# Transformer trunk with windowed attention, chunked recurrence and feed-forward layers

A Trainium2 kernel in Tile, and a series of changes to it. Each change is traced through the code, then its result is given.

`run` walks `L` layers over 1024 channels and 512 tokens, kept as eight [128, 512] fp32 blocks. Activations and weights are split into a high and a low float32r part, and `mm3` accumulates three matmuls per K tile in PSUM. `attention` builds rotated `kT` and `qT`, then `attend` runs scores, softmax and output for each block of 128 queries as a generator whose stages interleave with those of the next block. `rwkv_group` handles two head pairs at a time and gets its per-chunk inverses, assembled from 32x32 blocks, from `rwkv_inverse`; results pass through DRAM tiles such as `atd` and `yrd`. Tiles of one tag share a fixed number of slots, and the semaphores that order engines and DMAs are generated from the recorded reads and writes of every tile.

## The inputs

The reference program's inputs, by name, type and shape:

~~~text
x: float32 [1, 512, 1024]
p: float32 [2, 1, 512, 256]
positions: int32 [1, 512]
norm_mix_pre: float32 [2, 1024]
w_in: float32 [2, 1024, 6944]
att_sinks: float32 [2, 16]
w_o_att: float32 [2, 1024, 1024]
rw_mu: float32 [2, 3360]
rw_w0: float32 [2, 1024]
rw_w2: float32 [2, 64, 1024]
rw_a0: float32 [2, 1024]
rw_a2: float32 [2, 64, 1024]
rw_g2: float32 [2, 160, 1024]
rw_k_k: float32 [2, 1024]
rw_k_a: float32 [2, 1024]
rw_r_k: float32 [2, 16, 64]
rw_gn_w: float32 [2, 1024]
rw_gn_b: float32 [2, 1024]
w_o_rw: float32 [2, 1024, 1024]
w_out: float32 [2, 1024, 1024]
norm_mix_post: float32 [2, 1024]
norm_ffn_pre: float32 [2, 1024]
w_up: float32 [2, 1024, 5632]
conv_w: float32 [2, 3, 5632]
conv_b: float32 [2, 5632]
w_down: float32 [2, 2816, 1024]
norm_ffn_post: float32 [2, 1024]
w_ple: float32 [2, 256, 1024]
w_ple_gate: float32 [2, 1024, 1024]
norm_ple: float32 [2, 1024]
~~~

## The kernel

This version passes the check below. Parts that the changes do not touch are left out, as marked.

~~~python
from contextlib import ExitStack
import numpy as np
import concourse.bass as bass
import concourse.tile as tile
from concourse import mybir
from concourse._compat import with_exitstack
from concourse.masks import make_identity
F32 = mybir.dt.float32
F32R = mybir.dt.float32r
I32 = mybir.dt.int32
AF = mybir.ActivationFunctionType
ALU = mybir.AluOpType
AX = mybir.AxisListType
PSUM = bass.MemoryType.PSUM
DRAM = bass.MemoryType.DRAM
P = 128
T = 512
DM = 1024
KT = DM // P
C = 64
NC = T // C
NB = T // P
TH = T // 2
PRIO = 3000
HALVES = (slice(0, TH), slice(TH, T))
FF = 2816
FT = FF // P
NORM_EPS = 1e-6
GN_EPS = 64e-5
DECAY = float(np.exp(-0.5))
NEG = -1e30
RSQRT_SEED = 1597463007.0
V_NAMES = [
# ... lines 34 to 38 left out
V_OFF = {}
# ... lines 40 to 43 left out
NV = _o
class Ctx:
    pass
class Trunk:
    def __init__(self, ctx, tc, a, out, L, dbg):
# ... lines 49 to 54 left out
        self.const = ctx.enter_context(tc.tile_pool(name="const", bufs=1))
        self.wpool = ctx.enter_context(tc.tile_pool(name="wpool", bufs=1))
        self.small = ctx.enter_context(tc.tile_pool(name="small", bufs=4))
        self.sp = ctx.enter_context(tc.tile_pool(name="spool", bufs=1))
        self.psm = ctx.enter_context(tc.tile_pool(name="psm", bufs=1, space=PSUM))
        self.pst = ctx.enter_context(tc.tile_pool(name="pst", bufs=2, space=PSUM))
        self.pss = ctx.enter_context(tc.tile_pool(name="pss", bufs=3, space=PSUM))
        self.dram = ctx.enter_context(tc.tile_pool(name="dram", bufs=1, space=DRAM))
        const = self.const
        self.ident = const.tile([P, P], F32, name="ident")
        make_identity(nc, self.ident)
        self.ones1 = const.tile([P, 1], F32, name="ones1")
        nc.vector.memset(self.ones1, 1.0)
    def constants(self):
        nc, const, ident = self.nc, self.const, self.ident
        self.blockones = const.tile([P, P], F32, name="blockones")
# ... lines 71 to 73 left out
        self.ind2 = const.tile([P, 2], F32, name="ind2")
# ... lines 75 to 77 left out
        self.smask = const.tile([P, T], F32, name="smask")
        nc.gpsimd.memset(self.smask, 1.0)
        nc.gpsimd.memset(self.smask.rearrange("p (c t) -> p c t", t=C)[:, :, 0:1], 0.0)
        self.amask = const.tile([P, P], F32, name="amask")
        nc.gpsimd.memset(self.amask, 1.0)
        for hf in range(2):
            av = self.amask[hf * 64:(hf + 1) * 64, :].rearrange("p (x t) -> p x t", x=2)
            for x, base in ((0, -1), (1, 0)):
                nc.gpsimd.affine_select(out=av[:, x], in_=av[:, x], pattern=[[1, 64]], base=base,
                                        channel_multiplier=-1, compare_op=ALU.is_ge, fill=0.0)
        self.ST = [const.tile([P, 2, 2, 64], F32, name=f"ST{i}") for i in range(2)]
        for t_ in self.ST:
            nc.gpsimd.memset(t_, 0.0)
    def att_constants(self, ap):
        nc = self.nc
        self.tmask = ap.tile([P, 2 * P], F32, name="tmask")
        nc.gpsimd.memset(self.tmask, 0.0)
        nc.gpsimd.affine_select(out=self.tmask, in_=self.tmask, pattern=[[-1, 2 * P]], base=P,
                                channel_multiplier=1, compare_op=ALU.is_ge, fill=NEG)
        nc.gpsimd.affine_select(out=self.tmask, in_=self.tmask, pattern=[[1, 2 * P]], base=-1,
                                channel_multiplier=-1, compare_op=ALU.is_ge, fill=NEG)
    def dump(self, name, ap, idx=None):
        if name in self.dbg:
            self.nc.sync.dma_start(self.dbg[name] if idx is None else self.dbg[name][idx], ap)
    def PM(self, cls="m"):
        if cls == "x":
            self.nx = (self.nx + 1) % 3
            cls = "mmf"[self.nx]
        return self.psm.tile([P, T], F32, name="p" + cls, tag="p" + cls, bufs={"m": 2, "f": 1}[cls])
    def PT(self, name="tp"):
        return self.pst.tile([P, T], F32, name=name, tag="tp")
    def PS(self, name="sc"):
        return self.pss.tile([P, T], F32, name=name, tag="sc")
    def dma(self, out, in_):
        return self.nc.sync.dma_start(out=out, in_=in_)
    def act(self, out, in_, func=AF.Copy, **kw):
        return self.nc.scalar.activation(out=out, in_=in_, func=func, **kw)
    def tt(self, out, in0, in1, op):
        return self.nc.vector.tensor_tensor(out=out, in0=in0, in1=in1, op=op)
    def ts(self, out, in0, s1, s2=None, op0=ALU.mult, op1=ALU.add):
        return self.nc.vector.tensor_scalar(out=out, in0=in0, scalar1=s1, scalar2=s2, op0=op0, **({} if s2 is None else {"op1": op1}))
    def stt(self, out, in0, s, in1, op0, op1):
        return self.nc.vector.scalar_tensor_tensor(out=out, in0=in0, scalar=s, in1=in1, op0=op0, op1=op1)
    def load_w(self, src, kn, width=P, cls="m", low=None):
        if cls == "x":
            self.nw = (self.nw + 1) % 2
            cls = "mf"[self.nw]
        nb = {"m": (2, 3, 3), "f": (1, 2, 2)}[cls]
        w = self.wpool.tile([P, kn, width], F32, name="w", tag="w" + cls, bufs=nb[0])
        self.dma(w, src)
        wh = self.wpool.tile([P, kn, width], F32R, name="wh", tag="wh" + cls, bufs=nb[1])
        self.act(wh, w)
        if low is not None:
            for lw in low:
                self.lo_eng.tensor_tensor(out=wh[lw], in0=w[lw], in1=wh[lw].bitcast(F32), op=ALU.subtract)
            kn = low[0][1].start
            if kn == 0:
                return wh, None
            w, wh_ = w[:, :kn], wh
            wh = wh[:, :kn]
        wl = self.wpool.tile([P, kn, width], F32R, name="wl", tag="wl" + cls, bufs=nb[2])
        self.lo_eng.tensor_tensor(out=wl, in0=w, in1=wh.bitcast(F32), op=ALU.subtract)
        return (wh if low is None else wh_), wl
    def raw_w(self, src, width, A):
        res = []
        n, k0 = src.shape[1], 0
        while k0 < n:
            kn = min(4, n - k0)
            w = A("raw").rearrange("p (k x) -> p k x", k=4)[:, :kn, :width]
            self.last_raw = self.dma(w, src[:, k0:k0 + kn, :]).ins
            res.append(w)
            k0 += kn
        return res
    def split_raw(self, raws, A):
        res = []
        for w in raws:
            kn, width = w.shape[1:]
            wh, wl = (A(x, F32R).rearrange("p (k x) -> p k x", k=4)[:, :kn, :width] for x in ("kwh", "kwl"))
            self.act(wh, w)
            self.lo_eng.tensor_tensor(out=wl, in0=w, in1=wh.bitcast(F32), op=ALU.subtract)
            res += [(wh[:, k], wl[:, k]) for k in range(kn)]
        return res
    def load_wk(self, src, width=P):
        res = []
        n = src.shape[1]
        for k0 in range(0, n, 4):
            kn = min(4, n - k0)
            wh, wl = self.load_w(src[:, k0:k0 + kn, :], kn, width, self.cls)
            res += [(wh[:, k], wl[:, k]) for k in range(kn)]
        return res
    def proj_half(self, ps, ws, act, hs):
        n = len(act)
        for k in range(n):
            self.mm3(ps[:, hs], ws[k], tuple(x[:, hs] for x in act[k]), k == 0, k == n - 1)
    def lead(self, jobs, act, A):
        raws = [self.raw_w(src, width, A) for _, src, width in jobs]
        yield
        out = []
        for i, (key, src, width) in enumerate(jobs):
            ps = self.PS("lead") if i < 3 else self.PM("m")
            out.append((key, ps, width, self.split_raw(raws[i], A)))
            self.proj_half(ps[:width], out[-1][3], act, HALVES[0])
        yield
# ... lines 181 to 183 left out
        yield
    def split(self, src, hi, lo):
        self.act(hi, src)
        self.tt(lo, src, hi.bitcast(F32), ALU.subtract)
        return hi, lo
    def mm3(self, ps, lhs, rhs, start, stop):
        (wh, wl), (ah, al) = lhs, rhs
        mm = self.nc.tensor.matmul
        mm(ps, wh, ah, start=start, stop=False)
        mm(ps, wh, al, start=False, stop=False)
        mm(ps, wl, ah, start=False, stop=stop)
    def proj(self, src, act, width=P, cls=None, key=None):
        if key in self.pre:
            return self.pre.pop(key)
        cls = cls or self.cls
        ps = self.PM(cls)
        n, k0 = len(act), 0
        while k0 < n:
            kn = min(4, n - k0)
            wh, wl = self.load_w(src[:, k0:k0 + kn, :], kn, width, cls)
            for k in range(kn):
                self.mm3(ps[:width], (wh[:, k], wl[:, k]), act[k0 + k], k0 + k == 0, k0 + k == n - 1)
            k0 += kn
        return ps
    def rsqrt(self, v, shape, name):
        y = self.small.tile(shape, F32, name=name + "y")
        self.ts(y.bitcast(I32), v.bitcast(I32), -0.5, RSQRT_SEED)
        t = self.small.tile(shape, F32, name=name + "t")
        for _ in range(3):
            self.tt(t, y, y, ALU.mult)
            self.stt(t, t, -0.5, v, ALU.mult, ALU.mult)
            self.stt(y, t, 1.5, y, ALU.add, ALU.mult)
        return y
    def rstd_half(self, acc, eps, hs):
        nc = self.nc
        ps = self.PT("ssq")
        for b in range(2):
            nc.tensor.matmul(ps[:, b:b + 1], acc[:, hs.start + b * P:hs.start + (b + 1) * P], self.ones1, start=b == 0, stop=b == 1)
        v = self.small.tile([P, 2], F32, name="nv")
        self.ts(v, ps[:, 0:2], 1.0 / DM, eps)
        y = self.rsqrt(v, [P, 2], "nr")
        pb = self.PT("rstd")
        for b in range(2):
            nc.tensor.matmul(pb[:, b * P:(b + 1) * P], y[:, b:b + 1].broadcast_to([P, P]), self.ident, start=True, stop=True)
        return pb[:, 0:TH]
    def addsq(self, acc, src, hs, first, N, eng=None):
        if first:
            return self.act(acc[:, hs], src, AF.Square)
        q = N("sq")
        i = self.act(q[:, hs], src, AF.Square)
        (eng or self.nc.vector).tensor_tensor(out=acc[:, hs], in0=acc[:, hs], in1=q[:, hs], op=ALU.add)
        return i
    def pre_sq(self, xs, N, hs):
        acc = N("acc")
        for k in range(KT):
            i = self.addsq(acc, xs[k][:, hs], hs, k == 0, N)
        self.last_sq = i.ins
        return acc
    def pre_norm(self, xs, acc, g, N, hb, hs):
        rs = self.rstd_half(acc, NORM_EPS, hs)
        for k in range(KT):
            t = N("hn")
            self.stt(t[:, hs], xs[k][:, hs], g[:, k:k + 1], rs, ALU.mult, ALU.mult)
            hi, lo = (x[:, hs] for x in hb[k])
            self.last_hi = self.act(hi, t[:, hs]).ins
            self.tt(lo, t[:, hs], hi.bitcast(F32), ALU.subtract)
    def post_norm(self, ys, acc, g, eps, xs, hs):
        rs = self.rstd_half(acc, eps, hs)
        for k in range(KT):
            self.stt(ys[k][:, hs], ys[k][:, hs], g[:, k:k + 1], rs, ALU.mult, ALU.mult)
            self.nc.gpsimd.tensor_tensor(out=xs[k][:, hs], in0=xs[k][:, hs], in1=ys[k][:, hs], op=ALU.add)
    def dt(self, name, n=DM):
        return self.dram.tile([n, T], F32, name=name)
    @staticmethod
    def row(t, k):
        return t[k * P:(k + 1) * P, :]
    @staticmethod
    def alloc(pool, tag, bufs):
        def f(name, dt=F32):
            return pool.tile([P, T], dt, name=name, tag=tag, bufs=bufs)
        return f
    def load_vec(self, l):
        vec = self.const.tile([P, NV], F32, name="vec", bufs=1)
        self.dma(vec, self.a["vecs"][l])
        def vv(n):
            o, c = V_OFF[n]
            return vec[:, o:o + c]
        self.vv = vv
    def derived(self, n, s1, s2, name):
        t = self.const.tile([P, V_OFF[n][1]], F32, name=name, bufs=1)
        self.ts(t, self.vv(n), s1, s2)
        return t
    def shift(self, ps, n, col, t, parts=P):
        mu = self.vv("mu_" + n)[:parts, col:col + 1]
        self.act(t[:parts], ps[:parts], scale=self.om[n][:parts, col:col + 1])
        self.stt(t[:parts, 1:], ps[:parts, :T - 1], mu, t[:parts, 1:], ALU.mult, ALU.add)
        return t
    def trig(self, N, csd):
        nc = self.nc
        freq = self.const.tile([P, 2], F32, name="freq")
# ... lines 284 to 307 left out
    def lora(self, l, N, W):
# ... lines 309 to 333 left out
        for j in range(8):
            gw = self.load_w(a["w_g"][l, j], 2, low=((slice(64, 96), slice(1, 2)),))
            gp = self.PM()
            self.mm3(gp, (gw[0][:, 0], gw[1][:, 0]), sg[0], True, False)
            self.nc.tensor.matmul(gp, gw[0][0:96, 1], sg[1], start=False, stop=True)
            g = N("g")
            self.act(g, gp)
            self.dma(self.row(self.gd, j), g)
    def attention(self, l, ap, N, F):
        nc, a, h, small = self.nc, self.a, self.h, self.small
        Q, V, O = self.alloc(ap, "Q", 10), self.alloc(ap, "V", 2), self.alloc(ap, "O", 8)
        cosT, sinT = (self.alloc(ap, "cs", 2)(n) for n in ("cosT", "sinT"))
        self.dma(sinT, self.row(self.csd, 0))
        self.dma(cosT, self.row(self.csd, 1))
        def rope(ps, early=False):
            q, t = Q("q"), N("qs")
            if early:
                self.act(q, ps)
                ps = q
            for b in range(4):
                self.act(t[b * 32:b * 32 + 32], ps[(b ^ 1) * 32:(b ^ 1) * 32 + 32])
            self.tt(q, ps, cosT, ALU.mult)
            self.tt(t, t, sinT, ALU.mult)
            self.tt(q, q, t, ALU.add)
            return q
        kT = [rope(self.proj(a["w_k_att"][l, j], h, key="k%d" % j), True) for j in range(2)]
        vps = [self.PM() for _ in range(2)]
        for kq in range(4):
            wv = self.load_w(a["w_v_att"][l, :, kq * 2:(kq + 1) * 2, :], 2, 256)
            for tt in range(NB):
                o_ = vps[tt // 2][:, (tt % 2) * 256:(tt % 2 + 1) * 256]
                for k2 in range(2):
                    hh, hl = (x[:, tt * P:(tt + 1) * P] for x in h[kq * 2 + k2])
                    first = kq == 0 and k2 == 0 and tt % 2 == 0
                    last = kq == 3 and k2 == 1 and tt % 2 == 1
                    nc.tensor.matmul(o_, hh, wv[0][:, k2], start=first, stop=False)
                    nc.tensor.matmul(o_, hh, wv[1][:, k2], start=False, stop=False)
                    nc.tensor.matmul(o_, hl, wv[0][:, k2], start=False, stop=last)
        vt = [V("vt").rearrange("p (b x) -> p b x", b=2) for _ in range(2)]
        for i in range(2):
            self.act(vt[i], vps[i].rearrange("p (b x) -> p b x", b=2))
        qT = []
        self.atd = self.dt(f"atd{l}")
        sink = self.vv("sink").rearrange("p (g i) -> p g i", g=2)
        live = []
        for gp in range(2):
            for j in range(4):
                qT.append(rope(self.proj(a["w_q"][l, gp * 4 + j], h)))
                self.dump("qT", qT[-1], gp * 4 + j)
            o = [O("o") for _ in range(4)]
            for n in range(NB):
                live.append(self.attend(gp, n, qT, kT, vt, o, sink[:, gp], N))
                next(live[-1])
                if len(live) > 1:
                    next(live[-2]); next(live[-2])
                    live = live[-1:]
        for it in live:
            for _ in it:
                pass
        self.tad = self.dt(f"tad{l}")
        self.gate(l, "w_ga", F, self.tad)
    def att_out(self, l, F, o_act):
        self.mad = self.dt(f"mad{l}")
        for m in range(KT):
            t = F("ta")
            self.dma(t, self.row(self.tad, m))
            ps = self.proj(self.a["w_oa"][l, m], o_act)
            self.stt(t, t, 1.0, ps, ALU.add, ALU.mult)
            self.dma(self.row(self.mad, m), t)
    def attend(self, gp, n, qT, kT, vt, o, sink, N):
        nc, small = self.nc, self.small
        kb = [n] if n == 0 else [n - 1, n]
        KW = P * len(kb)
        tm = self.tmask[:, P:] if n == 0 else self.tmask
        mx = small.tile([P, 8], F32, name="mx")
        sm = [N("sm") for _ in range(4)]
        for ih in range(2):
            for par in range(2):
                r_ = slice(par * 64, par * 64 + 64)
                sc = self.PT("scores")
                for x in range(2):
                    i = 2 * ih + x
                    scv = sc[:, x * 256:x * 256 + KW]
                    nc.tensor.matmul(scv, qT[gp * 4 + i][r_, n * P:(n + 1) * P], kT[gp][r_, kb[0] * P:(n + 1) * P],
                                     start=True, stop=True)
                for x in range(2):
                    i = 2 * ih + x
                    c_ = 2 * i + par
                    scv = sc[:, x * 256:x * 256 + KW]
                    nc.vector.tensor_tensor_reduce(out=sm[i][:, par * 256:par * 256 + KW], in0=scv, in1=tm, scale=1.0,
                                                   scalar=NEG, op0=ALU.add, op1=ALU.max, accum_out=mx[:, c_:c_ + 1])
        m_, nm, es, den, rec = (small.tile([P, 8], F32, name=x) for x in ("m_", "nm", "es", "den", "rec"))
        self.stt(m_, mx, 0.125, sink, ALU.mult, ALU.max)
        self.ts(nm, m_, -1.0)
        self.tt(es, sink, m_, ALU.subtract)
        yield
        self.act(es, es, AF.Exp)
        vs = [(2 * i + par, sm[i][:, par * 256:par * 256 + KW]) for i in range(4) for par in range(2)]
        for c_, v_ in vs:
            self.act(v_, v_, AF.Exp, scale=0.125, bias=nm[:, c_:c_ + 1], accum_out=den[:, c_:c_ + 1])
        self.tt(den, den, es, ALU.add)
        nc.vector.reciprocal(out=rec, in_=den)
        for c_, v_ in vs:
            self.ts(v_, v_, rec[:, c_:c_ + 1])
        yield
        ov = self.PS("ov")
        for par in range(2):
            pts = []
            for b in range(len(kb)):
                tp = self.PS("pT")
                for i in range(4):
                    nc.tensor.transpose(tp[:, i * P:(i + 1) * P], sm[i][:, par * 256 + b * P:par * 256 + (b + 1) * P], self.ident)
                pt = N("pt")
                self.act(pt, tp)
                pts.append(pt)
            g_ = (2 * gp + par) * 64
            for b in range(len(kb)):
                nc.tensor.matmul(ov[par * 64:par * 64 + 64], vt[kb[b] // 2][:, kb[b] % 2, g_:g_ + 64], pts[b],
                                 start=b == 0, stop=b == len(kb) - 1)
        for i in range(4):
            self.act(o[i][:, n * P:(n + 1) * P], ov[:, i * P:(i + 1) * P])
        if n == NB - 1:
            for i in range(4):
                self.dump("o", o[i], gp * 4 + i)
                self.dma(self.row(self.atd, gp * 4 + i), o[i])
        yield
    def rwkv(self, l, rp):
        self.od = []
        R = Ctx()
        R.T = self.alloc(rp, "T", 7)
        R.U = self.alloc(rp, "U", 3)
        self.scr = rp.tile([64, 2, 256], F32, name="scr")
        R.rp = rp
        self.bvd = self.dt(f"bvd{l}")
        R.yact = []
        for grp in range(4):
            self.rwkv_group(l, grp, R)
        return R
    def rwkv_prep(self, l, j, gi, R, X2, DC, ssp, nd):
        nc, a, h, vv, dv, rp = self.nc, self.a, self.h, self.vv, self.dv, R.rp
        NP_ = 32
        c1 = slice(j, j + 1)
        Tm = R.T
        q = Ctx()
        def ch(t):
            return t.rearrange("p (c t) -> p c t", t=C)
# ... lines 480 to 494 left out
        q.AR = rp.tile([P, NC, 2, C], F32, name="AR", tag="AR", bufs=4)
        av, rv = q.AR[:, :, 0, :], q.AR[:, :, 1, :]
        bk = [rp.tile([P, T], F32, name="bk", tag="bk", bufs=4) for _ in range(2)]
        def bkv(x, hf):
            return bk[hf].rearrange("p (c x t) -> p c x t", x=2, t=C)[:, :, x, :]
        sq = Tm("kksq")
        self.act(sq, k, AF.Square, scale=vv("k_k")[:, c1])
        ssb = self.PT("ss")
        nc.tensor.matmul(ssb[0:2], self.ind2, sq, start=True, stop=True)
        self.act(sq[0:2], ssb[0:2])
        ssv = sq[0:2].rearrange("h (c b x) -> h c b x", b=2, x=32)
        for b in range(2):
            o_ = b * NP_ + gi * 16
            for hh in range(2):
                self.dma(ssp[o_ + hh * 8:o_ + hh * 8 + 8, :], ssv[hh:hh + 1, :, b, :])
        self.stt(av[:, :, 1:], ch(k)[:, :, 1:], dv["nkk"][:, c1], ch(D)[:, :, :C - 1], ALU.mult, ALU.mult)
        self.ts(av[:, :, 0:1], ch(k)[:, :, 0:1], dv["nkk"][:, c1])
        b1 = Tm("b1")
        self.stt(b1, ta, 1.0, k, ALU.add, ALU.mult)
        self.ts(ta, ta, dv["ka1"][:, c1], dv["ka2"][:, c1])
        self.tt(k, k, ta, ALU.mult)
        for hf in range(2):
            ts_ = slice(hf * 4, hf * 4 + 4)
            self.stt(bkv(0, hf), ch(b1)[:, ts_], dv["hkk"][:, c1], ch(Di)[:, ts_], ALU.mult, ALU.mult)
            self.tt(bkv(1, hf), ch(k)[:, ts_], ch(Di)[:, ts_], ALU.mult)
        r = self.shift(self.proj(a["w_r"][l, j], h), "r", j, Tm("r"))
        self.tt(rv, ch(r), ch(D), ALU.mult)
        self.stt(r, r, vv("r_k")[:, c1], k, ALU.mult, ALU.mult)
        q.AM = [rp.tile([P, NC, P], F32, name="AM", tag="AM", bufs=8) for _ in range(2)]
# ... lines 524 to 536 left out
        for hf in range(2):
# ... lines 538 to 543 left out
            t = rp.tile([P, 4, P], F32, name="bkT", tag="bkT", bufs=6)
# ... lines 545 to 550 left out
        for c in range(4):
            nc.tensor.transpose(vp[:, c * P:(c + 1) * P], v[:, c * P:(c + 1) * P], self.ident)
        for par in range(2):
            self.act(X2[64:128, :, par, gi].rearrange("p c h x -> p c (h x)"),
                     vp[par * 64:par * 64 + 64].rearrange("p (c x) -> p c x", c=4))
        self.tt(v, bon, v, ALU.mult)
        self.dma(self.row(self.bvd, j), v)
        return q
    def rwkv_inverse(self, l, grp, R, pairs, ssp, nd):
        nc, rp, small = self.nc, R.rp, self.small
        G, NP_ = 2, 32
        NB_ = 2 * NP_
        zd = self.dram.tile([NB_, 32, 32], F32, name=f"zd{l}_{grp}")
        Z = [rp.tile([P, 2 * NC, 64], F32, name="Z", tag="Z", bufs=4) for _ in range(G)]
        flat = [z.rearrange("p c t -> p (c t)") for z in Z]
        rin = flat[0].rearrange("p (s t) -> p s t", t=32)
        zt = flat[1][:, 0:512].rearrange("p (i t) -> p i t", t=32)
        rs = small.tile([P, 32], F32, name="rs", bufs=2)
        self.ts(ssp[0:64], ssp[0:64], 1e-24, op0=ALU.max)
        nc.vector.reciprocal(out=rs[0:64], in_=ssp[0:64])
        self.dma(rs[64:128], rs[0:64])
        for hf in range(2):
            self.dma(rin[hf * 64:hf * 64 + 64], nd)
        nc.gpsimd.memset(zt, 0.0)
        for hf in range(2):
            h_ = slice(hf * 64, hf * 64 + 64)
            nc.vector.tensor_copy(out=flat[1][h_, hf:512:34], in_=rs[h_, hf::2])
        self.tt(rin, rin, rs.rearrange("p (o t) -> p o t", o=1).broadcast_to([P, 32, 32]), ALU.mult)
        tmp = flat[1][:, 512:648]
        for jj in range(31):
            nt, n = 31 - jj, jj // 2 + 1
            tv = tmp[:, :n * nt].rearrange("p (s t) -> p s t", t=nt)
            nc.vector.tensor_tensor(out=tv, in0=rin[:, jj:jj + 1, jj + 1:].broadcast_to([P, n, nt]),
                    in1=zt[:, :n, jj:jj + 1].broadcast_to([P, n, nt]), op=ALU.mult)
            nc.vector.tensor_tensor(out=zt[:, :n, jj + 1:], in0=zt[:, :n, jj + 1:], in1=tv, op=ALU.add)
        zdv = zd.rearrange("n (i h) t -> h n i t", h=2)
        for hf in range(2):
            self.dma(zdv[hf], zt[hf * 64:hf * 64 + 64])
        for gi in range(G):
            zv = Z[gi]
            z1 = zv[0:32, :, 32:64]
            for b in range(2):
                p0 = b * 32
                o_ = b * NP_ + gi * 16
                self.dma(zv[p0:p0 + 32, :, p0:p0 + 32], zd[o_:o_ + 16].rearrange("c s t -> s c t"))
            nc.vector.transpose(out=z1, in_=zv[0:32, :, 0:32])
            nc.gpsimd.memset(zv[32:64, :, 0:32], 0.0)
            t1p = self.PS("t1")
            for hh in range(2):
                for c in range(8):
                    x = hh * 8 + c
                    nc.tensor.matmul(t1p[32:64, x * 32:(x + 1) * 32], pairs[gi].AM[hh][0:32, c, 32:64], z1[:, x, :], start=True, stop=True)
            t1 = R.U("t1")
            self.act(t1[32:64], t1p[32:64])
            z12 = self.PS("z12")
            for x in range(16):
                nc.tensor.matmul(z12[0:32, x * 32:(x + 1) * 32], t1[32:64, x * 32:(x + 1) * 32], zv[32:64, x, 32:64], start=True, stop=True)
            nc.vector.tensor_copy(out=z1, in_=z12[0:32].rearrange("p (c x) -> p c x", x=32))
        return Z
    def rwkv_group(self, l, grp, R):
        nc, rp, small, vv = self.nc, R.rp, self.small, self.vv
        G = 2
        X2 = rp.tile([P, 4, 2, G, 2, 64], F32, name="X2", tag="X2", bufs=2)
        ssp = small.tile([P, 32], F32, name="ssp", bufs=2)
        DC = small.tile([P, G, NC], F32, name="DC")
        nd = self.dram.tile([64, 32, 32], F32, name=f"nd{l}_{grp}")
        pairs = [self.rwkv_prep(l, grp * G + gi, gi, R, X2, DC, ssp, nd) for gi in range(G)]
        Z = self.rwkv_inverse(l, grp, R, pairs, ssp, nd)
        st = None
        Y = []
        gh = [(gi, hh) for gi in range(G) for hh in range(2)]
        for c in range(NC):
            cp, par = c // 2, c % 2
            if c % 4 == 0:
                Y.append(rp.tile([P, 2, G, 2, 64], F32, name="Y", tag="Y", bufs=3))
# ... lines 626 to 662 left out
        for hf in range(2):
            yv = Y[hf].rearrange("p c g h x -> p (c g h) x")
            sm, vr = small.tile([P, 8], F32, name="gsum"), small.tile([P, 8], F32, name="gvar")
            nc.vector.tensor_reduce(out=sm, in_=yv, op=ALU.add, axis=AX.X)
            self.ts(sm, sm, 1.0 / 64)
            def b8(t):
                return t.rearrange("p (c o) -> p c o", o=1).broadcast_to([P, 8, 64])
            self.tt(yv, yv, b8(sm), ALU.subtract)
            sq = rp.tile([P, 8, 64], F32, name="gsq", tag="U", bufs=3)
# ... lines 672 to 675 left out
        for gi in range(G):
            j = grp * G + gi
            c1 = slice(j, j + 1)
            yt = self.PS("yt")
            for cp in range(4):
                nc.tensor.transpose(yt[:, cp * P:(cp + 1) * P], Y[cp // 2][:, cp % 2, gi].rearrange("p h x -> p (h x)"), self.ident)
            bv, g, o = R.U("bv"), R.U("g"), R.U("yo")
            self.dma(bv, self.row(self.bvd, j))
            self.dma(g, self.row(self.gd, j))
            self.act(o, yt, AF.Identity, scale=vv("gn_w")[:, c1], bias=vv("gn_b")[:, c1])
            self.tt(o, o, bv, ALU.add)
            self.tt(o, o, g, ALU.mult)
            self.dma(self.row(self.yrd, j), o)
    def gate(self, l, name, F, dst, nf=KT):
        for m in range(KT):
            ps = self.proj(self.a[name][l, m], self.h, cls="f" if m < nf else "x")
            t = F("gt")
            self.act(t, ps, AF.Tanh, scale=0.5)
            self.dma(self.row(dst, m), t)
    def run(self):
        nc, tc, a = self.nc, self.tc, self.a
        row = self.row
        H = self.alloc(self.sp, "H", 16)
        F = self.alloc(self.sp, "F", 3)
        self.csd = self.dt("csd", 2 * P)
        x_src = [row(a["xT"], k) for k in range(KT)]
        self.load_vec(0)
        xstack = ExitStack()
        xpool = xstack.enter_context(tc.tile_pool(name="x0", bufs=1))
        N = self.alloc(xpool, "N", 40)
        x0 = xpool.tile([P, KT, T], F32, name="x0")
        for hs in HALVES:
            self.dma(x0[:, :, hs], a["xT"].rearrange("(k p) t -> p k t", p=P)[:, :, hs])
        xs = [x0[:, k] for k in range(KT)]
        tail = lambda hs: None
        for l in range(self.L):
            vv = self.vv
            if l > 0:
                self.load_vec(l)
            hb = self.h = h = [(H("hh", F32R), H("hl", F32R)) for _ in range(KT)]
            jobs = [("wa", a["w_wa"][l], P), ("g0", a["w_g1"][l], P), ("g1", a["w_g2"][l], 32)]
            jobs += [("k%d" % j, a["w_k_att"][l, j], P) for j in range(2)]
            ld = self.lead(jobs, h, N)
            next(ld)
            for hs in HALVES:
                with tc.high_priority(offset=PRIO):
# ... lines 722 to 741 left out
            WA = self.alloc(wst.enter_context(tc.tile_pool(name=f"wa{l}", bufs=1)), "WA", 3)
            with tc.tile_pool(name=f"att{l}", bufs=1) as ap:
                N = self.alloc(ap, "N", 26)
                if l == 0:
                    self.constants()
                self.att_constants(ap)
                with tc.issue_after(self.last_hi):
                    self.lora(l, N, WA)
                    if l == 0:
                        self.trig(N, self.csd)
                    self.attention(l, ap, N, F)
            rst = ExitStack()
            rp = rst.enter_context(tc.tile_pool(name=f"rw{l}", bufs=1))
            R = self.rwkv(l, rp)
            self.tbd = self.dt(f"tbd{l}")
            self.gate(l, "w_gb", F, self.tbd, 2)
            o_act = []
            for j in range(8):
                t = R.T("o")
                self.dma(t, row(self.atd, j))
                o_act.append(self.split(t, H("oh", F32R), H("ol", F32R)))
            self.cls = "x"
            self.att_out(l, F, o_act)
            yact = []
            tags = ["T"] * 7 + ["bk"] * 4 + ["bkT"] * 5
            bufs = {"T": 7, "bk": 4, "bkT": 6}
            for j in range(8):
                t = F("yr")
                self.dma(t, row(self.yrd, j))
                hi, lo = (rp.tile([P, T], F32R, name="yr", tag=tags[2 * j + x], bufs=bufs[tags[2 * j + x]]) for x in range(2))
                yact.append(self.split(t, hi, lo))
                self.dump("yrw", hi.bitcast(F32), j)
            self.cls = "x"
            self.lo_eng = nc.vector
            mixed = []
# ... lines 777 to 787 left out
            fp = xstack.enter_context(tc.tile_pool(name=f"ff{l}", bufs=1))
            N = self.alloc(fp, "G", 64)
            def lin(src, act, As, evac):
                n = KT - len(As)
                acc = N("acc")
                ys = [N("yo") for _ in range(KT)]
                self.res = ys, acc
                def done(m, ps, hs):
                    sq = evac(ys[m][:, hs], ps[:, hs], m, hs)
                    self.addsq(acc, sq, hs, m == 0, N)
                for m in range(n):
                    done(m, self.proj(src(m), act), slice(0, T))
                raws = [A and self.raw_w(src(n + i), P, A) for i, A in enumerate(As)]
                yield
                ws = [A and self.split_raw(raws[i], A) for i, A in enumerate(As)]
                for hs in HALVES:
                    for i in range(len(As)):
                        ps = self.PM("x") if i < 3 or hs is HALVES[0] else self.PS("half")
                        self.proj_half(ps, ws[i] or self.load_wk(src(n + i)), act, hs)
                        done(n + i, ps, hs)
                    if hs is HALVES[0]:
                        yield
                yield
            def copy(y, ps, m, hs):
                self.act(y, ps)
                return ps
# ... lines 814 to 863 left out
            def ple(y, ps, m, hs):
                tg = N("tg")
                self.dma(y, row(ed, m)[:, hs])
                self.act(tg[:, hs], ps, AF.Tanh, scale=0.5)
                self.stt(y, tg[:, hs], 1.0, y, ALU.add, ALU.mult)
                return y
# ... lines 870 to 883 left out
            gp = self.const.tile([P, KT], F32, name="gple", bufs=1)
            nc.gpsimd.tensor_copy(out=gp, in_=vv("ple"))
            def tail(hs, ys=ys, acc=acc, gp=gp, xs=xs):
                self.post_norm(ys, acc, gp, 4 * NORM_EPS, xs, hs)
        for hs in HALVES:
# ... lines 889 to 894 left out
        def conv(m):
            ps = self.proj(a["w_up"][l, m], h, key=m)
            t = N("cv")
            self.act(t, ps, AF.Identity, scale=vv("cw2")[:, m:m + 1], bias=vv("cb")[:, m:m + 1])
            self.stt(t[:, 1:], ps[:, :T - 1], vv("cw1")[:, m:m + 1], t[:, 1:], ALU.mult, ALU.add)
            self.stt(t[:, 2:], ps[:, :T - 2], vv("cw0")[:, m:m + 1], t[:, 2:], ALU.mult, ALU.add)
            return t
# ... lines 902 to 909 left out
@with_exitstack
def trunk(ctx, tc, a, out, L=2, dbg=None):
    Trunk(ctx, tc, a, out, L, dbg).run()
IN_NAMES = ["xT", "pT", "positions", "freq", "vecs", "w_wa", "w_g1", "w_g2", "w_wa2", "w_g", "w_k_att", "w_v_att", "w_q",
            "w_ga", "w_gb", "w_oa", "w_or", "w_k", "w_r", "w_v", "w_out", "w_up", "w_dn", "w_ple", "w_pg"]
def layout(inp):
    i = {k: np.asarray(v) for k, v in inp.items()}
    L = i["w_in"].shape[0]
    def tiles(w, width=P):
        l_, k_, n_ = w.shape
        r = w.reshape(l_, k_ // P, P, n_ // width, width).transpose(0, 3, 2, 1, 4)
        return np.ascontiguousarray(r)
    def cols(v):
        return v.reshape(L, -1, P).transpose(0, 2, 1)
# ... lines 924 to 930 left out
    d["freq"] = np.ascontiguousarray(np.stack([np.tile(f, 4), np.tile(sg, 2)], 1))
# ... lines 932 to 968 left out
def kernel(**inputs):
# ... lines 970 to 974 left out
    for name in IN_NAMES:
        arr = np.ascontiguousarray(d[name])
        arrays[f"in_{name}_dram"] = arr
        aps[name] = nc.dram_tensor(f"in_{name}_dram", arr.shape, mybir.dt.from_np(arr.dtype), kind="ExternalInput").ap()
    out = nc.dram_tensor("out_0_dram", (DM, T), F32, kind="ExternalOutput").ap()
# ... lines 980 to 984 left out
~~~

## The check

Each version is built for the chip and then run in the instruction-level simulator with its race detector on. The run must end, and the outputs must be finite and agree with the reference within bounds. A version can fail by a data race (a PSUM bank conflict among them), a semaphore race, a deadlock, NaN or inf, wrong values, a read of memory that it has not written, or a refusal by the build. The simulator fills memory that was never written with NaN and refuses most reads of bytes that still belong to an earlier tile. Tile gives a tile its slot at its first write; tiles of one tag take their slots in the order in which the code first writes them, while other ready work may be reordered; a deadlock over slots is found when the kernel is built.

## Change 1, to the kernel above

~~~diff
--- before.py
+++ after.py
@@ -375,21 +375,16 @@
         qT = []
         self.atd = self.dt(f"atd{l}")
         sink = self.vv("sink").rearrange("p (g i) -> p g i", g=2)
-        live = []
         for gp in range(2):
             for j in range(4):
                 qT.append(rope(self.proj(a["w_q"][l, gp * 4 + j], h)))
                 self.dump("qT", qT[-1], gp * 4 + j)
             o = [O("o") for _ in range(4)]
             for n in range(NB):
-                live.append(self.attend(gp, n, qT, kT, vt, o, sink[:, gp], N))
-                next(live[-1])
-                if len(live) > 1:
-                    next(live[-2]); next(live[-2])
-                    live = live[-1:]
-        for it in live:
-            for _ in it:
-                pass
+                self.attend(gp, n, qT, kT, vt, o, sink[:, gp], N)
+            for i in range(4):
+                self.dump("o", o[i], gp * 4 + i)
+                self.dma(self.row(self.atd, gp * 4 + i), o[i])
         self.tad = self.dt(f"tad{l}")
         self.gate(l, "w_ga", F, self.tad)
     def att_out(self, l, F, o_act):
@@ -426,7 +421,6 @@
         self.stt(m_, mx, 0.125, sink, ALU.mult, ALU.max)
         self.ts(nm, m_, -1.0)
         self.tt(es, sink, m_, ALU.subtract)
-        yield
         self.act(es, es, AF.Exp)
         vs = [(2 * i + par, sm[i][:, par * 256:par * 256 + KW]) for i in range(4) for par in range(2)]
         for c_, v_ in vs:
@@ -435,7 +429,6 @@
         nc.vector.reciprocal(out=rec, in_=den)
         for c_, v_ in vs:
             self.ts(v_, v_, rec[:, c_:c_ + 1])
-        yield
         ov = self.PS("ov")
         for par in range(2):
             pts = []
@@ -452,11 +445,6 @@
                                  start=b == 0, stop=b == len(kb) - 1)
         for i in range(4):
             self.act(o[i][:, n * P:(n + 1) * P], ov[:, i * P:(i + 1) * P])
-        if n == NB - 1:
-            for i in range(4):
-                self.dump("o", o[i], gp * 4 + i)
-                self.dma(self.row(self.atd, gp * 4 + i), o[i])
-        yield
     def rwkv(self, l, rp):
         self.od = []
         R = Ctx()
@@ -686,9 +674,9 @@
             self.tt(o, o, bv, ALU.add)
             self.tt(o, o, g, ALU.mult)
             self.dma(self.row(self.yrd, j), o)
-    def gate(self, l, name, F, dst, nf=KT):
+    def gate(self, l, name, F, dst):
         for m in range(KT):
-            ps = self.proj(self.a[name][l, m], self.h, cls="f" if m < nf else "x")
+            ps = self.proj(self.a[name][l, m], self.h, cls="f")
             t = F("gt")
             self.act(t, ps, AF.Tanh, scale=0.5)
             self.dma(self.row(dst, m), t)
@@ -754,13 +742,13 @@
             rp = rst.enter_context(tc.tile_pool(name=f"rw{l}", bufs=1))
             R = self.rwkv(l, rp)
             self.tbd = self.dt(f"tbd{l}")
-            self.gate(l, "w_gb", F, self.tbd, 2)
+            self.gate(l, "w_gb", F, self.tbd)
             o_act = []
             for j in range(8):
                 t = R.T("o")
                 self.dma(t, row(self.atd, j))
                 o_act.append(self.split(t, H("oh", F32R), H("ol", F32R)))
-            self.cls = "x"
+            self.cls = "m"
             self.att_out(l, F, o_act)
             yact = []
             tags = ["T"] * 7 + ["bk"] * 4 + ["bkT"] * 5
~~~

The change turns `attend` from a staged generator into a plain call, moves the `atd` stores after the block loop, and gives `gate` class "f" and `att_out` class "m" throughout. Two things are to be checked: whether every column block of `o[i]` is written before its store to `atd`, and whether the "sc", "pf" and "pm" slots are always released before the next tile of their tag needs one.

With its three `yield` lines gone, `attend` is an ordinary function, so each call in `for n in range(NB):` emits its whole body. The call for `n` ends with `self.act(o[i][:, n * P:(n + 1) * P], ov[:, i * P:(i + 1) * P])` for four `i`, and four calls cover columns 0 to 511 of each `o[i]`. The `atd` stores follow that loop and read all four blocks, so the recorded read-after-write dependences hold each store behind its four writes. Two groups take 8 "O" tiles from 8 slots.

With two key blocks, "sc" tiles are first written in the order `tp`, `tp`, `ov`, `tp`, `tp`, over three slots. The third `tp` takes the first one's slot, whose last reader `self.act(pt, tp)` stands earlier and needs nothing from `ov`; the fourth follows the second alike. The four closing copies free `ov`.

In `gate`, the `AF.Tanh` copy empties the single "pf" tile before the next `proj`. In `att_out`, `self.stt(t, t, 1.0, ps, ALU.add, ALU.mult)` empties each "pm" tile. None of these tiles waits on a later one.

Verdict: it passes the check.

Result: the version passed the check.

## Change 2, on top of change 1

~~~diff
--- before.py
+++ after.py
@@ -89,7 +89,12 @@
         for t_ in self.ST:
             nc.gpsimd.memset(t_, 0.0)
     def att_constants(self, ap):
-        nc = self.nc
+        nc, ident = self.nc, self.ident
+        self.perm = ap.tile([P, P], F32, name="perm")
+        iview = ident.rearrange("p (h x d) -> p h x d", h=2, x=2)
+        pview = self.perm.rearrange("p (h x d) -> p h x d", h=2, x=2)
+        nc.gpsimd.tensor_copy(out=pview[:, :, 0, :], in_=iview[:, :, 1, :])
+        nc.gpsimd.tensor_copy(out=pview[:, :, 1, :], in_=iview[:, :, 0, :])
         self.tmask = ap.tile([P, 2 * P], F32, name="tmask")
         nc.gpsimd.memset(self.tmask, 0.0)
         nc.gpsimd.affine_select(out=self.tmask, in_=self.tmask, pattern=[[-1, 2 * P]], base=P,
@@ -375,6 +380,7 @@
         qT = []
         self.atd = self.dt(f"atd{l}")
         sink = self.vv("sink").rearrange("p (g i) -> p g i", g=2)
+        live = []
         for gp in range(2):
             for j in range(4):
                 qT.append(rope(self.proj(a["w_q"][l, gp * 4 + j], h)))
@@ -408,13 +414,10 @@
                 sc = self.PT("scores")
                 for x in range(2):
                     i = 2 * ih + x
+                    c_ = 2 * i + par
                     scv = sc[:, x * 256:x * 256 + KW]
                     nc.tensor.matmul(scv, qT[gp * 4 + i][r_, n * P:(n + 1) * P], kT[gp][r_, kb[0] * P:(n + 1) * P],
                                      start=True, stop=True)
-                for x in range(2):
-                    i = 2 * ih + x
-                    c_ = 2 * i + par
-                    scv = sc[:, x * 256:x * 256 + KW]
                     nc.vector.tensor_tensor_reduce(out=sm[i][:, par * 256:par * 256 + KW], in0=scv, in1=tm, scale=1.0,
                                                    scalar=NEG, op0=ALU.add, op1=ALU.max, accum_out=mx[:, c_:c_ + 1])
         m_, nm, es, den, rec = (small.tile([P, 8], F32, name=x) for x in ("m_", "nm", "es", "den", "rec"))
@@ -450,7 +453,7 @@
         R = Ctx()
         R.T = self.alloc(rp, "T", 7)
         R.U = self.alloc(rp, "U", 3)
-        self.scr = rp.tile([64, 2, 256], F32, name="scr")
+        self.scr = rp.tile([P, 2, 256], F32, name="scr")
         R.rp = rp
         self.bvd = self.dt(f"bvd{l}")
         R.yact = []
@@ -494,7 +497,7 @@
         for b in range(2):
             o_ = b * NP_ + gi * 16
             for hh in range(2):
-                self.dma(ssp[o_ + hh * 8:o_ + hh * 8 + 8, :], ssv[hh:hh + 1, :, b, :])
+                self.dma(ssp[64 + o_ + hh * 8:64 + o_ + hh * 8 + 8, :], ssv[hh:hh + 1, :, b, :])
         self.stt(av[:, :, 1:], ch(k)[:, :, 1:], dv["nkk"][:, c1], ch(D)[:, :, :C - 1], ALU.mult, ALU.mult)
         self.ts(av[:, :, 0:1], ch(k)[:, :, 0:1], dv["nkk"][:, c1])
         b1 = Tm("b1")
@@ -547,42 +550,37 @@
     def rwkv_inverse(self, l, grp, R, pairs, ssp, nd):
         nc, rp, small = self.nc, R.rp, self.small
         G, NP_ = 2, 32
-        NB_ = 2 * NP_
-        zd = self.dram.tile([NB_, 32, 32], F32, name=f"zd{l}_{grp}")
+        zd = self.dram.tile([2 * NP_, 32, 32], F32, name=f"zd{l}_{grp}")
+        ud = self.dram.tile([NP_, 32, 32], F32, name=f"ud{l}_{grp}")
         Z = [rp.tile([P, 2 * NC, 64], F32, name="Z", tag="Z", bufs=4) for _ in range(G)]
-        flat = [z.rearrange("p c t -> p (c t)") for z in Z]
-        rin = flat[0].rearrange("p (s t) -> p s t", t=32)
-        zt = flat[1][:, 0:512].rearrange("p (i t) -> p i t", t=32)
-        rs = small.tile([P, 32], F32, name="rs", bufs=2)
-        self.ts(ssp[0:64], ssp[0:64], 1e-24, op0=ALU.max)
-        nc.vector.reciprocal(out=rs[0:64], in_=ssp[0:64])
-        self.dma(rs[64:128], rs[0:64])
-        for hf in range(2):
-            self.dma(rin[hf * 64:hf * 64 + 64], nd)
+        rin, zt = (z[64:128].rearrange("p c t -> p (c t)").rearrange("p (s t) -> p s t", t=32) for z in Z)
+        ssp = ssp[64:128]
+        self.dma(rin, nd)
+        self.ts(ssp, ssp, 1e-24, op0=ALU.max)
+        rs = small.tile([P, 32], F32, name="rs", bufs=2)[64:128]
+        nc.vector.reciprocal(out=rs, in_=ssp)
+        self.tt(rin, rin, rs.rearrange("p (o t) -> p o t", o=1).broadcast_to([2 * NP_, 32, 32]), ALU.mult)
         nc.gpsimd.memset(zt, 0.0)
-        for hf in range(2):
-            h_ = slice(hf * 64, hf * 64 + 64)
-            nc.vector.tensor_copy(out=flat[1][h_, hf:512:34], in_=rs[h_, hf::2])
-        self.tt(rin, rin, rs.rearrange("p (o t) -> p o t", o=1).broadcast_to([P, 32, 32]), ALU.mult)
-        tmp = flat[1][:, 512:648]
+        nc.vector.tensor_copy(out=zt.rearrange("p s t -> p (s t)")[:, ::33], in_=rs)
+        tmp = self.scr[64:128, 0]
         for jj in range(31):
-            nt, n = 31 - jj, jj // 2 + 1
-            tv = tmp[:, :n * nt].rearrange("p (s t) -> p s t", t=nt)
-            nc.vector.tensor_tensor(out=tv, in0=rin[:, jj:jj + 1, jj + 1:].broadcast_to([P, n, nt]),
-                    in1=zt[:, :n, jj:jj + 1].broadcast_to([P, n, nt]), op=ALU.mult)
-            nc.vector.tensor_tensor(out=zt[:, :n, jj + 1:], in0=zt[:, :n, jj + 1:], in1=tv, op=ALU.add)
-        zdv = zd.rearrange("n (i h) t -> h n i t", h=2)
-        for hf in range(2):
-            self.dma(zdv[hf], zt[hf * 64:hf * 64 + 64])
+            nt = 31 - jj
+            tv = tmp[:, :(jj + 1) * nt].rearrange("p (s t) -> p s t", t=nt)
+            self.tt(tv, rin[:, jj:jj + 1, jj + 1:].broadcast_to([2 * NP_, jj + 1, nt]),
+                    zt[:, :jj + 1, jj:jj + 1].broadcast_to([2 * NP_, jj + 1, nt]), ALU.mult)
+            self.tt(zt[:, :jj + 1, jj + 1:], zt[:, :jj + 1, jj + 1:], tv, ALU.add)
+        nc.vector.tensor_copy(out=rin[0:NP_], in_=zt[0:NP_].rearrange("p s t -> p t s"))
+        self.dma(ud, rin[0:NP_])
+        self.dma(zd, zt)
         for gi in range(G):
             zv = Z[gi]
             z1 = zv[0:32, :, 32:64]
+            nc.gpsimd.memset(zv[32:64, :, 0:32], 0.0)
+            self.dma(z1, ud[gi * 16:gi * 16 + 16].rearrange("q t s -> t q s"))
             for b in range(2):
                 p0 = b * 32
                 o_ = b * NP_ + gi * 16
                 self.dma(zv[p0:p0 + 32, :, p0:p0 + 32], zd[o_:o_ + 16].rearrange("c s t -> s c t"))
-            nc.vector.transpose(out=z1, in_=zv[0:32, :, 0:32])
-            nc.gpsimd.memset(zv[32:64, :, 0:32], 0.0)
             t1p = self.PS("t1")
             for hh in range(2):
                 for c in range(8):
~~~

The change moves `ssp` and the `rwkv_inverse` recurrence to partitions 64 to 127, loads `z1` through a new `ud`, and pairs each score matmul with its reduction. Two things are to be checked: whether `z1` loaded from `ud` is the per-chunk transpose of the block loaded from `zd`, and whether `scr[64:128, 0]` holds all `(jj + 1) * nt` products of every step without disturbing other uses of `scr`.

The recurrence leaves entry (s, t) of chunk q at `zt[q, s, t]`. The copy through `rearrange("p s t -> p t s")` puts it at `rin[q, t, s]`, and `ud` receives chunks 0 to 31, those with `b = 0`. Loading by `"q t s -> t q s"` gives `z1[t, q, s]`, while the `b = 0` load from `zd`, with `o_ = gi * 16`, gives `zv[s, q, t]`. The same chunks meet as transposes, and recorded dependences on `ud` and `zd` put loads after stores. The sources sit in partitions 64 to 127, the loads in 0 to 63.

Step `jj` needs (jj + 1)(31 - jj) columns: 31 at 0, 255 at 14 and 16, and 256 at 15. `scr[64:128, 0]` has 256. The uses of `scr` in the lines left out fitted the former shape `[64, 2, 256]`, and recorded dependences order any that meet these bytes.

The eight `ssp` stores of a group fill rows 64 to 127, which `ssp[64:128]` selects. In the score loop the second `start=True` clears written-bits, not data, as the Trainium skill's "PSUM — Partial Sum Buffer" states, and accesses to one bank are serialized, so that matmul does not write the bank while the first reduction reads it.

Verdict: it passes the check.

Result: the version passed the check.

## Change 3, on top of change 1

~~~diff
--- before.py
+++ after.py
@@ -89,7 +89,12 @@
         for t_ in self.ST:
             nc.gpsimd.memset(t_, 0.0)
     def att_constants(self, ap):
-        nc = self.nc
+        nc, ident = self.nc, self.ident
+        self.perm = ap.tile([P, P], F32, name="perm")
+        iview = ident.rearrange("p (h x d) -> p h x d", h=2, x=2)
+        pview = self.perm.rearrange("p (h x d) -> p h x d", h=2, x=2)
+        nc.gpsimd.tensor_copy(out=pview[:, :, 0, :], in_=iview[:, :, 1, :])
+        nc.gpsimd.tensor_copy(out=pview[:, :, 1, :], in_=iview[:, :, 0, :])
         self.tmask = ap.tile([P, 2 * P], F32, name="tmask")
         nc.gpsimd.memset(self.tmask, 0.0)
         nc.gpsimd.affine_select(out=self.tmask, in_=self.tmask, pattern=[[-1, 2 * P]], base=P,
@@ -375,6 +380,7 @@
         qT = []
         self.atd = self.dt(f"atd{l}")
         sink = self.vv("sink").rearrange("p (g i) -> p g i", g=2)
+        live = []
         for gp in range(2):
             for j in range(4):
                 qT.append(rope(self.proj(a["w_q"][l, gp * 4 + j], h)))
@@ -408,13 +414,10 @@
                 sc = self.PT("scores")
                 for x in range(2):
                     i = 2 * ih + x
+                    c_ = 2 * i + par
                     scv = sc[:, x * 256:x * 256 + KW]
                     nc.tensor.matmul(scv, qT[gp * 4 + i][r_, n * P:(n + 1) * P], kT[gp][r_, kb[0] * P:(n + 1) * P],
                                      start=True, stop=True)
-                for x in range(2):
-                    i = 2 * ih + x
-                    c_ = 2 * i + par
-                    scv = sc[:, x * 256:x * 256 + KW]
                     nc.vector.tensor_tensor_reduce(out=sm[i][:, par * 256:par * 256 + KW], in0=scv, in1=tm, scale=1.0,
                                                    scalar=NEG, op0=ALU.add, op1=ALU.max, accum_out=mx[:, c_:c_ + 1])
         m_, nm, es, den, rec = (small.tile([P, 8], F32, name=x) for x in ("m_", "nm", "es", "den", "rec"))
@@ -450,7 +453,7 @@
         R = Ctx()
         R.T = self.alloc(rp, "T", 7)
         R.U = self.alloc(rp, "U", 3)
-        self.scr = rp.tile([64, 2, 256], F32, name="scr")
+        self.scr = rp.tile([P, 2, 256], F32, name="scr")
         R.rp = rp
         self.bvd = self.dt(f"bvd{l}")
         R.yact = []
@@ -494,7 +497,7 @@
         for b in range(2):
             o_ = b * NP_ + gi * 16
             for hh in range(2):
-                self.dma(ssp[o_ + hh * 8:o_ + hh * 8 + 8, :], ssv[hh:hh + 1, :, b, :])
+                self.dma(ssp[64 + o_ + hh * 8:64 + o_ + hh * 8 + 8, :], ssv[hh:hh + 1, :, b, :])
         self.stt(av[:, :, 1:], ch(k)[:, :, 1:], dv["nkk"][:, c1], ch(D)[:, :, :C - 1], ALU.mult, ALU.mult)
         self.ts(av[:, :, 0:1], ch(k)[:, :, 0:1], dv["nkk"][:, c1])
         b1 = Tm("b1")
@@ -581,8 +584,6 @@
                 p0 = b * 32
                 o_ = b * NP_ + gi * 16
                 self.dma(zv[p0:p0 + 32, :, p0:p0 + 32], zd[o_:o_ + 16].rearrange("c s t -> s c t"))
-            nc.vector.transpose(out=z1, in_=zv[0:32, :, 0:32])
-            nc.gpsimd.memset(zv[32:64, :, 0:32], 0.0)
             t1p = self.PS("t1")
             for hh in range(2):
                 for c in range(8):
~~~

The change adds `perm`, pairs each score matmul with its reduction, widens `scr`, stores `ssp` rows at an offset of 64, and drops a transpose and a memset from `rwkv_inverse`. Two things are to be checked: whether the `ssp` rows that `rwkv_inverse` reads are those `rwkv_prep` writes, and whether `z1` and `zv[32:64, :, 0:32]` hold the transposed block and zeros when they are read.

In `rwkv_prep`, `o_ = b * NP_ + gi * 16` takes 0, 16, 32 and 48, and `hh` adds 0 or 8. The stores now go to `ssp[64 + o_ + hh * 8:64 + o_ + hh * 8 + 8, :]`, eight runs of eight rows: 64 to 127. In the version it starts from, the same runs filled rows 0 to 63. `rwkv_inverse` keeps `self.ts(ssp[0:64], ssp[0:64], 1e-24, op0=ALU.max)`, which reads rows 0 to 63. None of those stores touches these rows, so in the first group this read meets bytes that nothing has written. A chip would invert leftover bytes instead of the sums of squares.

`z1` and `zv[32:64, :, 0:32]` form a second fault. In `Z[0]` they hold bytes of `rin`, neither a transpose nor zeros. In `Z[1]`, `zt` and `tmp` end at flat column 647, while `z1` for `x = 10` starts at 672.

That fault comes later. The first `t1p` matmuls read `rin` bytes made by the multiply with `rs`, and `rs` needs the reciprocal of `ssp[0:64]`.

Verdict: it reads memory that it has not written, or goes out of bounds.

Result: the version read memory that it had not written, or went out of bounds.

~~~text
RuntimeError: Attempt to read data for sbuf tensor ssp_2355 (id: 421) accessed memory that's uninitialized
~~~

## Change 4, on top of change 1

~~~diff
--- before.py
+++ after.py
@@ -89,7 +89,12 @@
         for t_ in self.ST:
             nc.gpsimd.memset(t_, 0.0)
     def att_constants(self, ap):
-        nc = self.nc
+        nc, ident = self.nc, self.ident
+        self.perm = ap.tile([P, P], F32, name="perm")
+        iview = ident.rearrange("p (h x d) -> p h x d", h=2, x=2)
+        pview = self.perm.rearrange("p (h x d) -> p h x d", h=2, x=2)
+        nc.gpsimd.tensor_copy(out=pview[:, :, 0, :], in_=iview[:, :, 1, :])
+        nc.gpsimd.tensor_copy(out=pview[:, :, 1, :], in_=iview[:, :, 0, :])
         self.tmask = ap.tile([P, 2 * P], F32, name="tmask")
         nc.gpsimd.memset(self.tmask, 0.0)
         nc.gpsimd.affine_select(out=self.tmask, in_=self.tmask, pattern=[[-1, 2 * P]], base=P,
@@ -345,18 +350,16 @@
         cosT, sinT = (self.alloc(ap, "cs", 2)(n) for n in ("cosT", "sinT"))
         self.dma(sinT, self.row(self.csd, 0))
         self.dma(cosT, self.row(self.csd, 1))
-        def rope(ps, early=False):
+        def rope(ps):
             q, t = Q("q"), N("qs")
-            if early:
-                self.act(q, ps)
-                ps = q
-            for b in range(4):
-                self.act(t[b * 32:b * 32 + 32], ps[(b ^ 1) * 32:(b ^ 1) * 32 + 32])
-            self.tt(q, ps, cosT, ALU.mult)
-            self.tt(t, t, sinT, ALU.mult)
+            self.act(q, ps)
+            sw = self.PT("swap")
+            nc.tensor.matmul(sw, self.perm, q, start=True, stop=True)
+            self.tt(t, sw, sinT, ALU.mult)
+            self.tt(q, q, cosT, ALU.mult)
             self.tt(q, q, t, ALU.add)
             return q
-        kT = [rope(self.proj(a["w_k_att"][l, j], h, key="k%d" % j), True) for j in range(2)]
+        kT = [rope(self.proj(a["w_k_att"][l, j], h, key="k%d" % j)) for j in range(2)]
         vps = [self.PM() for _ in range(2)]
         for kq in range(4):
             wv = self.load_w(a["w_v_att"][l, :, kq * 2:(kq + 1) * 2, :], 2, 256)
@@ -408,13 +411,10 @@
                 sc = self.PT("scores")
                 for x in range(2):
                     i = 2 * ih + x
+                    c_ = 2 * i + par
                     scv = sc[:, x * 256:x * 256 + KW]
                     nc.tensor.matmul(scv, qT[gp * 4 + i][r_, n * P:(n + 1) * P], kT[gp][r_, kb[0] * P:(n + 1) * P],
                                      start=True, stop=True)
-                for x in range(2):
-                    i = 2 * ih + x
-                    c_ = 2 * i + par
-                    scv = sc[:, x * 256:x * 256 + KW]
                     nc.vector.tensor_tensor_reduce(out=sm[i][:, par * 256:par * 256 + KW], in0=scv, in1=tm, scale=1.0,
                                                    scalar=NEG, op0=ALU.add, op1=ALU.max, accum_out=mx[:, c_:c_ + 1])
         m_, nm, es, den, rec = (small.tile([P, 8], F32, name=x) for x in ("m_", "nm", "es", "den", "rec"))
@@ -450,7 +450,7 @@
         R = Ctx()
         R.T = self.alloc(rp, "T", 7)
         R.U = self.alloc(rp, "U", 3)
-        self.scr = rp.tile([64, 2, 256], F32, name="scr")
+        self.scr = rp.tile([P, 2, 256], F32, name="scr")
         R.rp = rp
         self.bvd = self.dt(f"bvd{l}")
         R.yact = []
@@ -494,7 +494,7 @@
         for b in range(2):
             o_ = b * NP_ + gi * 16
             for hh in range(2):
-                self.dma(ssp[o_ + hh * 8:o_ + hh * 8 + 8, :], ssv[hh:hh + 1, :, b, :])
+                self.dma(ssp[64 + o_ + hh * 8:64 + o_ + hh * 8 + 8, :], ssv[hh:hh + 1, :, b, :])
         self.stt(av[:, :, 1:], ch(k)[:, :, 1:], dv["nkk"][:, c1], ch(D)[:, :, :C - 1], ALU.mult, ALU.mult)
         self.ts(av[:, :, 0:1], ch(k)[:, :, 0:1], dv["nkk"][:, c1])
         b1 = Tm("b1")
@@ -581,8 +581,6 @@
                 p0 = b * 32
                 o_ = b * NP_ + gi * 16
                 self.dma(zv[p0:p0 + 32, :, p0:p0 + 32], zd[o_:o_ + 16].rearrange("c s t -> s c t"))
-            nc.vector.transpose(out=z1, in_=zv[0:32, :, 0:32])
-            nc.gpsimd.memset(zv[32:64, :, 0:32], 0.0)
             t1p = self.PS("t1")
             for hh in range(2):
                 for c in range(8):
~~~

The change makes `rope` swap blocks by a matmul with `perm`, pairs score matmuls with reductions, widens `scr`, offsets `ssp` stores by 64, and drops a transpose and a memset from `rwkv_inverse`. Two things are to be checked: whether `z1` holds the transposed diagonal block before the `t1p` matmuls read it, and whether `ssp[0:64]` is written by `rwkv_prep` before `rwkv_inverse` reads it.

`z1` is `zv[0:32, :, 32:64]`, and the two loads from `zd` write `zv[0:32, :, 0:32]` and `zv[32:64, :, 32:64]`. Neither touches `z1`. In `Z[0]` it still holds bytes of `rin`; in `Z[1]`, `zt` covers flat columns 0 to 511 and `tmp` 512 to 647, while `z1` for `x = 10` begins at column 672. So the `t1p` matmuls have no transposed block to read. This fault lies behind another, because the first of them read `rin` bytes produced by the multiply with `rs`.

`rs` comes from `nc.vector.reciprocal(out=rs[0:64], in_=ssp[0:64])`, after `self.ts(ssp[0:64], ssp[0:64], 1e-24, op0=ALU.max)`. In `rwkv_prep` the eight stores of a group start at 64 plus 0, 8, 16 and so on to 56, eight rows each, and fill rows 64 to 127. The version it starts from put them in rows 0 to 63.

The `ALU.max` line therefore reads 64 rows that these stores leave untouched, and in the first group they hold nothing written. On a chip the scale factors would come from leftover bytes.

Verdict: it reads memory that it has not written, or goes out of bounds.

Result: the version read memory that it had not written, or went out of bounds.

~~~text
RuntimeError: Attempt to read data for sbuf tensor ssp_2343 (id: 421) accessed memory that's uninitialized
~~~
